# A change to a kernel

A Trainium2 kernel in Tile for eight cores. Each change is traced through the code before it is run; then its result is given, and at the end why.

## The inputs

From the reference program:

~~~python
D_MODEL = 1024
BATCH = 1
SEQ = 1024
DEPTH = 1
N_MEM = 256
MIX_WIDTH = D_MODEL
POOL_WIDTH = MIX_WIDTH // 2
POOL_GROUPS = 4
POOL_GROUP_DIM = POOL_WIDTH // POOL_GROUPS
POOL_WINDOWS = (2, 4, 8, 16)
GLA_VALUE_WIDTH = MIX_WIDTH - POOL_WIDTH
GLA_KEY_WIDTH = GLA_VALUE_WIDTH // 2
GLA_HEADS = 4
GLA_DK = GLA_KEY_WIDTH // GLA_HEADS
GLA_DV = GLA_VALUE_WIDTH // GLA_HEADS
GLA_GATE_RANK = 16
GLA_GATE_NORMALIZER = 16.0
GLA_CHUNK = 64
OFF_Q = POOL_WIDTH
OFF_K = OFF_Q + GLA_KEY_WIDTH
OFF_V = OFF_K + GLA_KEY_WIDTH
OFF_G = OFF_V + GLA_VALUE_WIDTH
OFF_R = OFF_G + GLA_GATE_RANK
IN_PROJ_WIDTH = OFF_R + GLA_VALUE_WIDTH
XATTN_HEADS = 4
XATTN_HEAD_DIM = D_MODEL // XATTN_HEADS
D_FF = 2816
CONV_WIDTH = 3
EPS = 1e-6
kernel_name = 'hybrid_pool_gla_memxattn_convffn'
_drawn_inputs = setup_float32
def setup_float32(seed: int = 0) -> dict:
    key = jax.random.key(0)
    ks = jax.random.split(key, 24)
    f32 = jnp.float32
    L = DEPTH
    def nrm(k, shape, scale):
        return jax.random.normal(k, shape, f32) * scale
    def gain(k, shape):
        return 1.0 + 0.05 * jax.random.normal(k, shape, f32)
    return {
        'x': jax.random.normal(ks[0], (BATCH, SEQ, D_MODEL), f32),
        'mem': jax.random.normal(ks[1], (BATCH, N_MEM, D_MODEL), f32),
        'norm_mix_w': gain(ks[2], (L, D_MODEL)),
        'w_in': nrm(ks[3], (L, D_MODEL, IN_PROJ_WIDTH), D_MODEL ** -0.5),
        'pool_w': nrm(ks[4], (L, POOL_GROUPS, POOL_GROUP_DIM, POOL_GROUP_DIM), POOL_GROUP_DIM ** -0.5),
        'pool_scale': 0.5 + 0.05 * jax.random.normal(ks[5], (L, POOL_WIDTH), f32),
        'gk_w2': nrm(ks[6], (L, GLA_GATE_RANK, GLA_KEY_WIDTH), GLA_GATE_RANK ** -0.5),
        'gk_b': nrm(ks[7], (L, GLA_KEY_WIDTH), 0.1),
        'gla_norm_w': gain(ks[8], (L, GLA_DV)),
        'w_out': nrm(ks[9], (L, MIX_WIDTH, D_MODEL), MIX_WIDTH ** -0.5),
        'norm_xattn_w': gain(ks[10], (L, D_MODEL)),
        'norm_mem_w': gain(ks[11], (L, D_MODEL)),
        'xattn_wq': nrm(ks[12], (L, D_MODEL, D_MODEL), D_MODEL ** -0.5),
        'xattn_wkv': nrm(ks[13], (L, D_MODEL, 2 * D_MODEL), D_MODEL ** -0.5),
        'xattn_wo': nrm(ks[14], (L, D_MODEL, D_MODEL), D_MODEL ** -0.5),
        'norm_ffn_w': gain(ks[15], (L, D_MODEL)),
        'ffn_w_up': nrm(ks[16], (L, D_MODEL, 2 * D_FF), D_MODEL ** -0.5),
        'ffn_conv_w': nrm(ks[17], (L, CONV_WIDTH, 2 * D_FF), CONV_WIDTH ** -0.5),
        'ffn_conv_b': nrm(ks[18], (L, 2 * D_FF), 0.01),
        'ffn_w_down': nrm(ks[19], (L, D_FF, D_MODEL), D_FF ** -0.5),
        'norm_final_w': gain(ks[20], (D_MODEL,)),
    }
def setup_float32(seed=0):
    import zlib
    import numpy as np
    out = dict(_drawn_inputs(seed))
    spreads = {}
    factors = {'gk_b': 3.033,
     'norm_xattn_w': 8.0,
     'norm_mem_w': 7.453,
     'ffn_conv_b': 48.639,
     'norm_ffn_w': 8.0}
    for name, (base, spread) in spreads.items():
        noise = np.random.default_rng([zlib.crc32(name.encode()), seed]).standard_normal(out[name].shape)
        drawn = base * np.exp(spread * noise) if base else spread * noise
        out[name] = __import__('jax').numpy.asarray(drawn.astype(out[name].dtype))
    for name, factor in factors.items():
        out[name] = (out[name] * factor).astype(out[name].dtype)
    return out
def setup_inputs():
    return {k: jnp.asarray(v).astype(jnp.bfloat16) for k, v in setup_float32(0).items()}
~~~

## The kernel

This version passes the check below.

~~~python
import ml_dtypes
import numpy as np
import concourse.bass as bass
from concourse import mybir
from concourse.libnrt import PhysicalAddress, get_dma_mask_from_physical, logical_to_physical_core_id
BF = mybir.dt.bfloat16
F32 = mybir.dt.float32
HF = mybir.dt.float16
U16 = mybir.dt.uint16
AF = mybir.ActivationFunctionType
ALU = mybir.AluOpType
AX = mybir.AxisListType
EPS = 1e-6
def input_shard_spec():
    ab = ("core_a", "core_b")
    return {
        "x": (None, ab, None),
        "mem": (None, "hbm", None),
        "pool_w": (None, "hbm", None, None),
        "pool_scale": (None, "hbm"),
        "gk_w2": (None, None, "hbm"),
        "gk_b": (None, "hbm"),
        "xattn_wq": (None, None, ab),
        "xattn_wo": (None, ab, None),
        "ffn_w_down": (None, "hbm", None),
    }
def _tables():
    shared = np.zeros((128, 384), np.float32)
    shared[:, 0:128] = np.eye(128)
    shared[:, 128:256] = 1.0 / 128
    j = np.arange(128)[:, None]
    i = np.arange(128)[None, :]
    shared[:, 256:384] = (i >= j)
    core = np.zeros((8, 128, 1032), np.float32)
    for c in range(8):
        p, s = c // 2, c % 2
        for jj in range(2):
            w = (2, 4, 8, 16)[2 * s + jj]
            base = jj * 512
            cnt = np.minimum(np.arange(128) + 1, w) if p == 0 else np.full(128, w)
            band = ((i >= j) & (i - j < w)).astype(np.float32)
            core[c, :, base:base + 128] = band / cnt[None, :] - np.eye(128)
            core[c, :, base + 128:base + 256] = band / w - np.eye(128)
            if p > 0:
                hr = np.arange(128)[:, None]
                halo = ((hr < 16) & (i - (hr - 16) < w)).astype(np.float32)
                core[c, :, base + 256:base + 384] = halo / w
            prev = (i - (j - 128) < w).astype(np.float32)
            core[c, :, base + 384:base + 512] = prev / w
        for t in range(3):
            core[c, :, 1024 + t] = 1.0 if t < p else 0.0
    return shared.astype(ml_dtypes.bfloat16), core.astype(np.float16)
def kernel(tc, ins, outs):
    nc = tc.nc
    out = outs[0]
    POOL = mybir.EngineType.Pool
    groups = [list(range(8))]
    sh_np, core_np = _tables()
    sh_d = nc.inline_tensor(sh_np, name="shared_tab")
    core_d = nc.inline_tensor(core_np, name="core_tab")
    pid = nc.sync.partition_id()
    pidV = nc.vector.partition_id()
    pidP = nc.gpsimd.partition_id()
    pidT = nc.tensor.partition_id()
    p256 = (pid // 2) * 256
    s = pid % 2
    def peer(arm, fn):
        lg = arm.logical
        r = lg % 8
        ph = logical_to_physical_core_id(lg - r + fn(r), arm.node_id_4, trn_type="TRN2")
        pa = PhysicalAddress.from_phys(ph)
        return r, pa, get_dma_mask_from_physical(arm.pa.phys, ph)
    with tc.sbuf_pool(name="sb", bufs=1) as sb, tc.sbuf_pool(name="wk", bufs=2) as wk, \
            tc.psum_pool(name="ps", bufs=8) as pp:
        def bank(dt=F32, n=512, name="bank"):
            return pp.tile([128, n], dt, name=name, tag="bank")
        share = {"PT": "mn", "rst": "kdz", "wdA": "win", "wdB": "wout", "x3": "x1", "h3s": "wqT", "h3T": "hT", "x2": "xt", "z_snd": "A_c",
                 "fin": "V_c", "h2T": "memT", "nfx": "wqq", "t0": "er", "P": "memt", "g_ph": "gT", "y_snd": "vp", "z_snd": "A_c"}
        def T(shape, dt, name):
            return sb.tile(shape, dt, name=name, tag=share.get(name, name))
        g_st = T([128, 8, 130], HF, "g_st")
        g_A = T([128, 8, 1024], HF, "g_A")
        g_V = T([128, 8, 1024], HF, "g_V")
        r_y = T([128, 1024], HF, "r_y")
        r_h = T([128, 1024], HF, "r_h")
        g_halo = T([128, 8, 16], HF, "g_halo")
        r_z = T([128, 1024], BF, "r_z")
        g_ph = T([128, 8, 256], HF, "g_ph")
        g_o = g_A[:].bitcast(BF)
        x2d = ins["x"][0]
        xt = T([128, 2, 1024], BF, "xt")
        sh = T([128, 384], BF, "sh")
        ct = T([128, 1032], HF, "ct")
        vra = T([32, 128], BF, "vra")
        vrb = T([32, 128], BF, "vrb")
        vrow = T([128, 128], BF, "vrow")
        sTm = T([128, 2, 2, 128], HF, "sTm")
        win = T([128, 8, 1040], BF, "win")
        wout = T([128, 4, 1024], BF, "wout")
        memt = T([128, 1024], BF, "memt")
        wkk = T([128, 8, 256], BF, "wkk")
        wvv = T([128, 8, 256], BF, "wvv")
        wqq = T([128, 8, 256], BF, "wqq")
        woo = T([128, 2, 1024], BF, "woo")
        poolw = T([128, 2, 128], BF, "poolw")
        gkw = T([16, 128], BF, "gkw")
        wup = T([128, 8, 2816], BF, "wup")
        nfw = T([128, 1024], BF, "nfw")
        nc.gpsimd.memset(vra[:], 0.0)
        nc.gpsimd.memset(sTm[:], 0.0)
        nc.gpsimd.memset(vrb[:], 0.0)
        epst = T([128, 1], F32, "epst")
        nc.gpsimd.memset(epst[:], EPS)
        c40 = T([128, 1], F32, "c40")
        nc.gpsimd.memset(c40[:], 40.0)
        def vec(dst, row, ap, eng):
            n = ap.shape[0] // 128
            eng.dma_start(out=dst[row:row + n, :], in_=ap.rearrange("(j f) -> j f", f=128))
        w_in = ins["w_in"][0]
        nc.gpsimd.memset(vrow[:], 0.0)
        def wload(dst, off, n):
            return nc.sync.dma_start(out=dst, in_=w_in[:, bass.ds(off, n)].rearrange("(k p) n -> p k n", p=128))
        for t in range(2):
            (nc.sync, nc.scalar)[t].dma_start(out=xt[:, t, :], in_=x2d[t * 128:(t + 1) * 128, :])
        nc.scalar.dma_start(out=sh[:], in_=sh_d[:, :])
        nc.scalar.preload_act_table_set("natural_log_exp_and_others")
        vec(vra, 0, ins["norm_mix_w"][0], nc.sync)
        vec(vra, 8, ins["gk_b"][0], nc.sync)
        vec(vra, 16, ins["norm_mem_w"][0], nc.sync)
        nc.sync.dma_start(out=win[:, :, 256:272], in_=w_in[:, 1536:1552].rearrange("(k p) n -> p k n", p=128))
        nc.sync.dma_start(out=wqq[:], in_=ins["xattn_wq"][0].rearrange("(k p) n -> p k n", p=128))
        nc.gpsimd.dma_start(out=gkw[:], in_=ins["gk_w2"][0])
        vec(vrb, 0, ins["norm_xattn_w"][0], nc.gpsimd)
        vec(vrb, 8, ins["gla_norm_w"][0], nc.gpsimd)
        vec(vrb, 9, ins["pool_scale"][0], nc.gpsimd)
        sP = pidP % 2
        vec(vrow, 24, ins["norm_ffn_w"][0], nc.gpsimd)
        for h in range(2):
            for t in range(3):
                vec(vrow, 36 + t * 22 + h * 11, ins["ffn_conv_w"][0, t, bass.ds(sP * 1408 + h * 2816, 1408)], nc.gpsimd)
            vec(vrow, 36 + 66 + h * 11, ins["ffn_conv_b"][0, bass.ds(sP * 1408 + h * 2816, 1408)], nc.gpsimd)
        wkv = ins["xattn_wkv"][0]
        wload(win[:, :, 128:256], s * 128 + 768, 128)
        wload(win[:, :, 272:528], s * 256 + 1024, 256)
        wload(win[:, :, 0:128], s * 128 + 512, 128)
        wload(win[:, :, 528:784], s * 256, 256)
        nc.sync.dma_start(out=memt[:], in_=ins["mem"][0])
        wload(win[:, :, 784:1040], s * 256 + 1552, 256)
        nc.sync.dma_start(out=wkk[:], in_=wkv[:, bass.ds(p256, 256)].rearrange("(k p) n -> p k n", p=128))
        nc.sync.dma_start(out=ct[:], in_=core_d[bass.ds(pid, 1), :, :].rearrange("o p f -> p (o f)"))
        nc.sync.dma_start(out=poolw[:], in_=ins["pool_w"][0].rearrange("g c d -> c g d"))
        w_out = ins["w_out"][0]
        def after(inst, on, cls="Sync"):
            tc.add_manual_dep(inst.ins, on.ins.name, mybir.DependencyInfo(getattr(mybir.DependencyClass, cls), mybir.DependencyReason.DATA), reason="order")
        w_up = ins["ffn_w_up"][0]
        def wup_load(i, on, ks=slice(0, 8)):
            hoff = (i // 2) * 384
            n = min(384, 1408 - hoff)
            h = i % 2
            d = nc.sync.dma_start(out=wup[:, ks, h * 1408 + hoff:h * 1408 + hoff + n],
                                  in_=w_up[:, bass.ds(s * 1408 + h * 2816 + hoff, n)].rearrange("(k p) n -> p k n", p=128)[:, ks, :])
            after(d, on)
        ident = sh[:, 0:128]
        ones = sh[:, 128:256]
        mask = sh[:, 256:384]
        def mm(o, l, r, st, sp):
            return nc.tensor.matmul(o, lhsT=l, rhs=r, start=st, stop=sp, skip_group_check=True)
        def warm(rhs, n):
            pj = bank(name="pj")
            for i in range(n):
                mm(pj[:], rhs[:, 0:128], rhs, True, True)
            return pj
        pj0 = warm(sTm[:].rearrange("p a b c -> p (a b c)"), 7)
        mm(pj0[:, 0:128], sTm[:, 0, 0, :], sTm[:, 0, bass.ds(pidT % 2, 1), :].rearrange("p o f -> p (o f)"), True, True)
        pva = bank(BF, 32, "pva")
        ca = T([128, 32], F32, "ca")
        def bc(ap, shape):
            return ap.unsqueeze(2).to_broadcast(shape)
        def rms_sq(x_ap, on_act):
            junk = sb.tile([128, 1024], BF, name="junk")
            ss = wk.tile([128, 1], F32, name="ss")
            if on_act:
                nc.scalar.activation(junk[:], x_ap, AF.Square, accum_out=ss[:])
            else:
                nc.vector.tensor_tensor_reduce(junk[:], x_ap, x_ap, 1.0, 0.0, ALU.mult, ALU.add, ss[:])
            return ss
        rsx = T([128, 2], F32, "rsx")
        def rms_rs(ss, rs=None):
            rs = wk.tile([128, 1], F32, name="rs") if rs is None else rs
            nc.scalar.activation(rs[:], ss[:], AF.Ln, scale=1.0 / 1024, bias=epst[:])
            nc.scalar.activation(rs[:], rs[:], AF.Exp, scale=-0.5)
            return rs
        def rms(x_ap, xn_ap, nrow, on_act, last=False):
            junk = sb.tile([128, 1024], BF, name="junk")
            ss = wk.tile([128, 1], F32, name="ss")
            if on_act:
                nc.scalar.activation(junk[0:nrow, :], x_ap, AF.Square, accum_out=ss[0:nrow, :])
            else:
                nc.vector.tensor_tensor_reduce(junk[0:nrow, :], x_ap, x_ap, 1.0, 0.0, ALU.mult, ALU.add, ss[0:nrow, :])
            rs = wk.tile([128, 1], F32, name="rs")
            nc.scalar.activation(rs[0:nrow, :], ss[0:nrow, :], AF.Ln, scale=1.0 / 1024, bias=epst[0:nrow, :])
            i = nc.scalar.activation(rs[0:nrow, :], rs[0:nrow, :], AF.Exp, scale=-0.5)
            nc.vector.tensor_scalar(xn_ap, x_ap, rs[0:nrow, :], None, ALU.mult)
            return i
        identh = T([128, 128], HF, "identh")
        sV = pidV % 2
        sT_ = pidT % 2
        prevV = (pidV + 6) % 8
        scr = T([128, 4], F32, "scr")
        nc.vector.tensor_copy(scr[:, 0:1], sTm[:, 0, 0, bass.ds(sV, 1)])
        nc.vector.tensor_copy(scr[:, 1:2], sTm[:, 0, 0, bass.ds(prevV, 1)])
        def transposes2(src):
            ps = [bank(HF, 640, "pta"), bank(HF, 384, "ptb")]
            for k in range(8):
                o, kk = (ps[0], k) if k < 5 else (ps[1], k - 5)
                nc.tensor.transpose(o[:, kk * 128:(kk + 1) * 128], src[:, k * 128:(k + 1) * 128], identh[:])
            return [p[:].rearrange("p (k r) -> p k r", r=128) for p in ps]
        def transposes(src, nrow, dt=HF):
            ident = identh[:] if dt == HF else sh[:, 0:128]
            ps = bank(dt, 1024, "pt")
            for k in range(8):
                nc.tensor.transpose(ps[:, k * 128:k * 128 + nrow], src[0:nrow, k * 128:(k + 1) * 128], ident[0:nrow, 0:nrow])
            return ps[:].rearrange("p (k r) -> p k r", k=8)
        ORD = {mybir.EngineType.PE, mybir.EngineType.Activation, mybir.EngineType.DVE}
        order = tc.manual_schedule(engines=ORD)
        order.__enter__()
        hT = T([128, 8, 256], HF, "hT")
        hR = hT[:]
        mn = T([128, 1024], HF, "mn")
        xns = [wk.tile([128, 1024], HF, name="xn") for _ in range(2)]
        sx = [wk.tile([128, 4], F32, name="ssh") for _ in range(2)]
        for t in range(2):
            jk = sb.tile([128, 1024], BF, name="junk")
            nc.scalar.activation(jk[:, 0:512], xt[:, t, 0:512], AF.Square, accum_out=sx[t][:, 0:1])
            nc.vector.tensor_tensor_reduce(jk[:, 512:1024], xt[:, t, 512:1024], xt[:, t, 512:1024], 1.0, 0.0, ALU.mult, ALU.add, sx[t][:, 1:2])
            nc.vector.tensor_scalar(sx[t][:, 2:3], sx[t][:, 1:2], 1.0 / 1024, EPS, ALU.mult, ALU.add)
        nc.vector.tensor_copy(identh[:], ident)
        nc.tensor.transpose(pva[:], vra[:], ident[0:32, 0:32])
        psx = []
        for t in range(2):
            r = rsx[:, t:t + 1]
            nc.scalar.activation(r, sx[t][:, 0:1], AF.Ln, scale=1.0 / 1024, bias=sx[t][:, 2:3])
            nc.scalar.activation(r, r, AF.Exp, scale=-0.5)
            nc.vector.tensor_scalar(xns[t][:], xt[:, t, :], r, None, ALU.mult)
            psx.append(transposes2(xns[t][:]))
        nc.vector.tensor_copy(ca[:], pva[:])
        wqT = T([128, 2, 1024], BF, "wqT")
        pw = [bank(BF, 1024, "pw") for _ in range(2)]
        for e in range(2):
            for k in range(8):
                nc.tensor.transpose(pw[e][:, k * 128:(k + 1) * 128], wqq[:, k, e * 128:(e + 1) * 128], ident)
        for t in range(2):
            ts = slice(t * 128, (t + 1) * 128)
            nc.vector.tensor_tensor(hT[:, 0:5, ts], psx[t][0], bc(ca[:, 0:5], [128, 5, 128]), ALU.mult)
            for k in range(5, 8):
                nc.scalar.mul(hT[:, k, ts], psx[t][1][:, k - 5, :], ca[:, k:k + 1])
        pg = bank(name="pg")
        for b in range(2):
            for k in range(8):
                mm(pg[:, b * 16:(b + 1) * 16], hR[:, k, b * 128:(b + 1) * 128], win[:, k, 256:272], k == 0, k == 7)
        glr = T([128, 2, 16], HF, "glr")
        nc.scalar.copy(glr[:], pg[:, 0:32].rearrange("p (b f) -> p b f", b=2))
        pglT = bank(HF, 256, "pglT")
        for b in range(2):
            nc.tensor.transpose(pglT[0:16, b * 128:(b + 1) * 128], glr[:, b, :], identh[:])
        gl = T([16, 256], HF, "gl")
        nc.scalar.copy(gl[:], pglT[0:16, :])
        for e in range(2):
            nc.vector.tensor_copy(wqT[:, e, :], pw[e][:])
        pgk = bank(name="pgk")
        pqk = bank(name="pqk")
        def mm_k(ks):
            for k in ks:
                mm(pqk[:, 256:512], win[:, k, 128:256], hR[:, k, :], k == 0, k == 7)
        mm_k(range(4))
        mm(pgk[:, 0:256], gkw[:], gl[:], True, True)
        mm_k(range(4, 8))
        vp = T([128, 2, 512], HF, "vp")
        pvv = bank(name="pvv")
        psm = bank(HF, 1024, "pt")
        for b in range(2):
            for k in range(8):
                mm(pvv[:, b * 256:(b + 1) * 256], hR[:, k, b * 128:(b + 1) * 128], win[:, k, 272:528], k == 0, k == 7)
        za = T([128, 256], F32, "za")
        zm = T([128, 256], F32, "zm")
        nc.scalar.activation(za[:], pgk[:, 0:256], AF.Abs, bias=ca[:, 8:9])
        nc.vector.tensor_scalar(zm[:], pgk[:, 0:256], ca[:, 8:9], 0.0, ALU.add, ALU.min)
        nc.scalar.activation(za[:], za[:], AF.Exp, scale=-1.0)
        nc.scalar.activation(za[:], za[:], AF.Ln, bias=1.0)
        lg = T([128, 256], F32, "lg")
        nc.vector.tensor_tensor(lg[:], zm[:], za[:], ALU.subtract)
        zero = T([128, 128], F32, "zero")
        nc.gpsimd.memset(zero[:], 0.0)
        G = T([128, 256], F32, "G")
        bss = [slice(b * 128, (b + 1) * 128) for b in range(2)]
        for b in range(2):
            nc.vector.tensor_tensor_scan(G[:, bss[b]], zero[:], lg[:, bss[b]], 0.0, ALU.add, ALU.add)
        gs = T([128, 6], F32, "gs")
        G2 = G[:].rearrange("p (b r) -> p b r", b=2)
        nc.vector.tensor_scalar(gs[:, 2:4], G2[:, :, 127], 1.0 / 16, None, ALU.mult)
        nc.vector.tensor_scalar(gs[:, 0:2], G2[:, :, 63], 1.0 / 16, None, ALU.mult)
        nc.vector.tensor_scalar(gs[:, 4:6], G2[:, :, 63], -1.0 / 16, None, ALU.mult)
        ee = T([128, 256], F32, "ee")
        ef = T([128, 256], F32, "ef")
        efz = T([128, 256], F32, "efz")
        eq = T([128, 256], F32, "eq")
        ek = T([128, 256], F32, "ek")
        for b in range(2):
            nc.scalar.activation(ee[:, bss[b]], G[:, bss[b]], AF.Exp, scale=-1.0 / 16, bias=gs[:, 2 + b:3 + b])
        nc.scalar.copy(vp[:, :, 0:256], pvv[:].rearrange("p (b n) -> p b n", b=2))
        nc.scalar.activation(ef[:], G[:], AF.Exp, scale=1.0 / 16)
        dec = [ef[:, b * 128 + 127:b * 128 + 128] for b in range(2)]
        ke = T([128, 256], HF, "ke")
        nc.vector.tensor_tensor(ke[:], pqk[:, 256:512], ee[:], ALU.mult)
        ptk = bank(HF, 512, "ptk")
        pq = bank(name="pq")
        for k in range(8):
            mm(pq[:, 0:256], win[:, k, 0:128], hR[:, k, :], k == 0, k == 7)
        pvo = bank(name="pvo")
        def mm_pool(b, ks):
            for k in ks:
                mm(pvo[:, b * 256:(b + 1) * 256], hR[:, k, b * 128:(b + 1) * 128], win[:, k, 528:784], k == 0, k == 7)
        mm_pool(0, range(2))
        for b in range(2):
            nc.tensor.transpose(ptk[:, bss[b]], ke[:, bss[b]], identh[:])
        pvb = ptk[:, 256:288].bitcast(BF)
        nc.tensor.transpose(pvb, vrb[:], ident[0:32, 0:32])
        ker = T([128, 256], HF, "ker")
        nc.vector.tensor_copy(ker[:], ptk[:, 0:256])
        st = T([128, 130], HF, "st")
        nc.vector.tensor_scalar(st[:, 128:130], dec[0].to_broadcast([128, 2]), dec[1], None, ALU.mult)
        nc.vector.tensor_copy(efz[:, 0:128], ef[:, 0:128])
        cb_ = T([128, 32], F32, "cb_")
        nc.vector.tensor_copy(cb_[:], pvb)
        cx = T([128, 8], F32, "cx")
        nc.vector.tensor_scalar(cx[:], cb_[:, 0:8], 1.0 / 16, None, ALU.mult)
        r0 = T([128, 6], F32, "r0")
        nc.vector.tensor_copy(r0[:, 0:1], rsx[:, bass.ds(sV, 1)])
        nc.vector.reciprocal(r0[:, 1:2], r0[:, 0:1])
        nc.vector.tensor_scalar(r0[:, 4:5], r0[:, 0:1], r0[:, 0:1], EPS, ALU.mult, ALU.mult)
        nc.vector.tensor_copy(r0[:, 5:6], rsx[:, bass.ds(1 - sV, 1)])
        diag0 = T([128, 128], HF, "diag0")
        nc.vector.tensor_scalar(diag0[:], identh[:], r0[:, 1:2], None, ALU.mult)
        mm_pool(0, range(2, 8))
        pkv = bank(name="pkv")
        for b in range(2):
            mm(pkv[:, b * 256:(b + 1) * 256], ker[:, bss[b]], vp[:, b, 0:256], True, True)
        mm_pool(1, range(8))
        for b in range(2):
            nc.scalar.activation(ek[:, bss[b]], G[:, bss[b]], AF.Exp, scale=-1.0 / 16, bias=gs[:, b:b + 1])
        sqm = rms_sq(memt[:], True)
        kv0 = T([128, 128], F32, "kv0")
        kvl = T([128, 2, 128], HF, "kvl")
        nc.gpsimd.memset(kvl[:], 0.0)
        hss = [slice(h * 64, (h + 1) * 64) for h in range(2)]
        for h in range(2):
            nc.scalar.copy(kv0[hss[h], :], pkv[hss[h], h * 128:(h + 1) * 128])
        for h in range(2):
            st_i = nc.vector.scalar_tensor_tensor(st[hss[h], 0:128], kv0[hss[h], :], ef[hss[h], 255:256], pkv[hss[h], 256 + h * 128:384 + h * 128], ALU.mult, ALU.add)
        rm = rms_rs(sqm)
        nc.scalar.copy(vp[:, :, 256:512], pvo[:].rearrange("p (b n) -> p b n", b=2))
        for b in range(2):
            nc.scalar.activation(eq[:, bss[b]], G[:, bss[b]], AF.Exp, scale=1.0 / 16, bias=gs[:, 4 + b:5 + b])
        nc.scalar.activation(efz[:, 128:256], G[:, 128:256], AF.Exp, scale=1.0 / 16, bias=gs[:, 2:3])
        after(nc.sync.dma_start(out=wvv[:], in_=wkv[:, bass.ds(p256 + 1024, 256)].rearrange("(k p) n -> p k n", p=128)), st_i)
        after(nc.sync.dma_start(out=wout[:, 0:2, :], in_=w_out[bass.ds(s * 256, 256), :].rearrange("(k p) n -> p k n", p=128)), st_i)
        memT = T([128, 8, 128], HF, "memT")
        with tc.collective(replica_groups=groups, sems=22,
                           shared_outs=[g_st[:], g_A[:], g_V[:], r_y[:], r_h[:], g_halo[:], r_z[:], g_ph[:]]) as cc:
            s_st, s_A, s_V, s_y, s_h, s_halo, s_z, s_ph, s_A2, s_V2, s_A3, *s_og = cc.sems
            def bcast(dst, src, sem):
                inc = cc.remote_dma_broadcast_einops(dst, src, remote_sem=sem, repeat="R p f -> S p R f")
                cc.wait_inc(sem, inc, acquire=[dst])
            def to_partner(dst, src, sem):
                for arm in tc.SwitchCoreId([POOL], n=256):
                    r, pa, m = peer(arm, lambda q: q ^ 1)
                    assert m == 0xFFFF
                    cc.remote_dma(dst, src, remote_sem=sem, pid=pa.pnc, routing_id=pa.rid, dma_engine_mask=m)
                cc.wait_inc(sem, 16, acquire=[dst])
            bcast(g_st[:], st[:], s_st)
            bcast(g_ph[0:16, :, :], vp[112:128, 1, 256:512], s_ph)
            nc.vector.tensor_scalar(mn[:], memt[:], rm[:], None, ALU.mult)
            pr = bank(name="pr")
            for h in range(2):
                if h == 1:
                    for k in range(8):
                        nc.tensor.transpose(psm[:, k * 128:(k + 1) * 128], mn[:, k * 128:(k + 1) * 128], identh[:])
                for k in range(8):
                    mm(pr[:, h * 256:(h + 1) * 256], win[:, k, 784 + h * 128:912 + h * 128], hR[:, k, :], k == 0, k == 7)
            kdz = T([128, 2, 256], F32, "kdz")
            nc.gpsimd.memset(kdz[:], 0.0)
            qsz = T([128, 2, 256], HF, "qsz")
            nc.gpsimd.memset(qsz[:], 0.0)
            qd = T([128, 256], F32, "qd")
            qs = T([128, 128], HF, "qs")
            for h in range(2):
                nc.vector.tensor_tensor(kdz[hss[h], h, :], pqk[hss[h], 256:512], ek[hss[h], :], ALU.mult)
            for k in range(8):
                nc.scalar.mul(memT[:, k, :], psm[:, k * 128:(k + 1) * 128], ca[:, 16 + k:17 + k])
            nc.vector.scalar_tensor_tensor(qd[:], pq[:, 0:256], 0.125, eq[:], ALU.mult, ALU.mult)
            ppl = bank(name="ppl")
            for g in range(2):
                ps_g = slice(256 + g * 128, 256 + (g + 1) * 128)
                b0 = g * 512
                mm(ppl[:, g * 256:g * 256 + 128], vp[:, 0, ps_g], ct[:, b0:b0 + 128], g == 0, False)
                mm(ppl[:, g * 256 + 128:g * 256 + 256], vp[:, 1, ps_g], ct[:, b0 + 128:b0 + 256], False, False)
                mm(ppl[:, g * 256 + 128:g * 256 + 256], vp[:, 0, ps_g], ct[:, b0 + 384:b0 + 512], False, False)
            psT = bank(name="psT")
            for h in range(2):
                for b in range(2):
                    c0 = (h * 2 + b) * 128
                    mm(psT[:, c0:c0 + 128], kdz[:, h, bss[b]].bitcast(mybir.dt.float32r), qd[:, bss[b]].bitcast(mybir.dt.float32r), True, True)
            for h in range(2):
                nc.vector.scalar_tensor_tensor(qsz[hss[h], h, :], pq[hss[h], 0:256], 0.125, efz[hss[h], :], ALU.mult, ALU.mult)
            er = T([128, 512], F32, "er")
            nc.scalar.activation(er[:], pr[:], AF.Relu, bias=c40[:])
            mcol = T([128, 4], F32, "mcol")
            nc.vector.tensor_copy(mcol[:], ct[:, 1024:1028])
            co = [None, None, mcol[:, 2:3]]
            qst = T([128, 3, 512], HF, "qst")
            qf = qsz[:].rearrange("p a b -> p (a b)")
            nc.vector.tensor_scalar(qst[:, 2, :], qf, co[2], None, ALU.mult)
            dm = T([128, 8], F32, "dm")
            gsv = g_st[:].rearrange("p (a t) f -> p t a f", t=2)
            got_st = nc.vector.tensor_copy(dm[:, 0:3], gsv[:, bass.ds(sV, 1), 0:3, 128].rearrange("p t a -> p (t a)"))
            after(nc.sync.dma_start(out=wout[:, 2:4, :], in_=w_out[bass.ds(s * 256 + 512, 256), :].rearrange("(k p) n -> p k n", p=128)), got_st)
            after(nc.sync.dma_start(out=woo[:], in_=ins["xattn_wo"][0].rearrange("(k p) n -> p k n", p=128)), got_st)
            wup_load(0, got_st, slice(0, 4))
            nc.vector.scalar_tensor_tensor(dm[:, 0:3], dm[:, 0:3], -1.0, mcol[:, 0:3], ALU.add, ALU.mult)
            nc.vector.tensor_scalar(dm[:, 0:3], dm[:, 0:3], 1.0, None, ALU.add)
            nc.vector.tensor_scalar(dm[:, 5:6], mcol[:, 1:2], dm[:, 2:3], None, ALU.mult)
            nc.vector.tensor_scalar(dm[:, 4:5], mcol[:, 0:1], dm[:, 1:2], dm[:, 2:3], ALU.mult, ALU.mult)
            co[0], co[1] = dm[:, 4:5], dm[:, 5:6]
            for t in (1, 0):
                nc.vector.tensor_scalar(qst[:, t, :], qf, co[t], None, ALU.mult)
            nc.vector.copy_predicated(sTm[:].rearrange("p h b i -> p (h b) i"), mask.bitcast(U16).unsqueeze(1).to_broadcast([128, 4, 128]),
                                      psT[:].rearrange("p (a i) -> p a i", a=4))
            nc.vector.scalar_tensor_tensor(qs[:], pq[:, 128:256], 0.125, ef[:, 128:256], ALU.mult, ALU.mult)
            for h in range(2):
                nc.gpsimd.tensor_copy(kvl[hss[h], h, :], kv0[hss[h], :])
            nc.scalar.activation(er[:], er[:], AF.Exp, scale=-1.0, bias=c40[:])
            nc.scalar.activation(er[:], er[:], AF.Ln, bias=1.0)
            def proj_mem(name, w):
                pk = bank(name="pk")
                for e in range(2):
                    for k in range(8):
                        mm(pk[:, e * 128:(e + 1) * 128], w[:, k, e * 128:(e + 1) * 128], memT[:, k, :], k == 0, k == 7)
                t = T([128, 2, 128], HF, name)
                return t, pk
            kT, pkk = proj_mem("kT", wkk)
            po = bank(name="po")
            for t in (2, 1, 0):
                for h in range(2):
                    mm(po[:, h * 256:(h + 1) * 256], g_st[:, bass.ds(2 * t + sT_, 1), 0:128].rearrange("p o f -> p (o f)"), qst[:, t, h * 256:(h + 1) * 256], t == 2 and h == 0, False)
            for h in range(2):
                mm(po[:, h * 256 + 128:h * 256 + 256], kvl[:, h, :], qs[:], False, False)
            for h in range(2):
                for b in range(2):
                    c0 = (h * 2 + b) * 128
                    mm(po[:, c0:c0 + 128], vp[:, b, h * 128:(h + 1) * 128], sTm[:, h, b, :], False, h == 1 and b == 1)
            o2 = T([128, 512], BF, "o2")
            nc.scalar.activation(o2[:], po[:], AF.Square)
            nc.scalar.activation(er[:], er[:], AF.Exp, scale=-1.0)
            ph = T([128, 256], HF, "ph")
            nc.gpsimd.memset(ph[:], 0.0)
            nc.vector.tensor_copy(ph[0:16, :], g_ph[0:16, bass.ds(prevV, 1), :].rearrange("p o f -> p (o f)"))
            og = T([128, 512], BF, "og")
            for g in range(2):
                mm(ppl[:, g * 256:g * 256 + 128], ph[:, g * 128:(g + 1) * 128], ct[:, g * 512 + 256:g * 512 + 384], False, g == 1)
            plT = T([128, 512], HF, "plT")
            nc.vector.tensor_copy(kT[:].rearrange("p a b -> p (a b)"), pkk[:, 0:256])
            nc.vector.tensor_copy(plT[:], ppl[:])
            A_c = T([128, 1024], HF, "A_c")
            def a_mm(hf):
                pA = bank(name="pA")
                for k4 in range(4):
                    k = hf * 4 + k4
                    for e in range(2):
                        mm(pA[:, k4 * 128:(k4 + 1) * 128], wqT[:, e, k * 128:(k + 1) * 128], kT[:, e, :], e == 0, e == 1)
                return pA
            def a_ev(k0, k1, pA):
                n = k1 - k0
                o = (k0 % 4) * 128
                nc.vector.tensor_tensor(A_c[:, k0 * 128:k1 * 128].rearrange("p (k m) -> p k m", k=n),
                                        pA[:, o:o + n * 128].rearrange("p (k m) -> p k m", k=n), bc(cx[:, k0:k1], [128, n, 128]), ALU.mult)
            pA0 = a_mm(0)
            pms = bank(name="pms")
            mm(pms[:], ones, o2[:], True, True)
            pmx = bank(name="pmx")
            for g in range(2):
                mm(pmx[:, g * 256:(g + 1) * 256], poolw[:, g, :], plT[:, g * 256:(g + 1) * 256], True, True)
            feat = T([128, 4, 256], HF, "feat")
            gate = T([128, 512], F32, "gate")
            nc.vector.scalar_tensor_tensor(gate[:], pr[:], cb_[:, 8:9], er[:], ALU.mult, ALU.mult)
            nc.vector.tensor_tensor(og[:], po[:], gate[:], ALU.mult)
            rst = T([128, 512], F32, "rst")
            nc.scalar.activation(rst[:], pms[:], AF.Ln, bias=epst[:])
            nc.scalar.mul(feat[:, 0, :], pmx[:, 0:256], cb_[:, 9:10])
            nc.scalar.mul(feat[:, 1, :], pmx[:, 256:512], cb_[:, 10:11])
            rsh = T([128, 512], HF, "rsh")
            nc.scalar.activation(rsh[:], rst[:], AF.Exp, scale=-0.5)
            a_ev(0, 2, pA0)
            bcast(g_A[:, :, 0:256], A_c[:, 0:256], s_A)
            nc.vector.tensor_tensor(feat[:, 2:4, :].rearrange("p a b -> p (a b)"), og[:], rsh[:], ALU.mult)
            pA1 = a_mm(1)
            pys = [bank(name="pys") for _ in range(4)]
            def wout_mm(i, fs):
                off = (1 - sT_) if i < 2 else sT_
                for f in fs:
                    mm(pys[i][:], feat[:, f, bass.ds(off * 128, 128)], wout[:, f, (i % 2) * 512:(i % 2) * 512 + 512], f == 0 and i < 2, f == 3 and i < 2)
            for n in range(2):
                mm(pys[2 + n][:], ident, xt[:, bass.ds(sT_, 1), n * 512:n * 512 + 512].rearrange("p o f -> p (o f)"), True, False)
            y_snd = T([128, 1024], HF, "y_snd")
            for n in range(2):
                wout_mm(n, (0, 1))
            for n in range(2):
                wout_mm(n, (2, 3))
                if n == 0:
                    nc.vector.tensor_scalar(y_snd[:, 0:512], pys[0][:], r0[:, 5:6], None, ALU.mult)
                else:
                    nc.scalar.mul(y_snd[:, 512:1024], pys[1][:], r0[:, 5:6])
            a_ev(2, 4, pA0)
            a_ev(4, 8, pA1)
            to_partner(r_y[:], y_snd[:], s_y)
            bcast(g_A[:, :, 256:640], A_c[:, 256:640], s_A2)
            bcast(g_A[:, :, 640:1024], A_c[:, 640:1024], s_A3)
            hsl = [slice(n * 512, (n + 1) * 512) for n in range(2)]
            xr = pys[2:4]
            for n in range(2):
                wout_mm(2 + n, (0, 1, 2, 3))
            xs = wk.tile([128, 1024], HF, name="xn")
            hn = wk.tile([128, 1024], HF, name="xn")
            junk = sb.tile([128, 1024], BF, name="junk")
            ss = wk.tile([128, 4], F32, name="ssh")
            nc.scalar.mul(xs[:, hsl[0]], xr[0][:], r0[:, 0:1])
            nc.vector.tensor_scalar(xs[:, hsl[1]], xr[1][:], r0[:, 0:1], None, ALU.mult)
            vT, pkv_ = proj_mem("vT", wvv)
            nc.scalar.copy(vT[:].rearrange("p a b -> p (a b)"), pkv_[:, 0:256])
            pv = bank(BF, 128, "pv")
            nc.tensor.transpose(pv[:], vrow[:], ident)
            h2T = T([128, 8, 128], HF, "h2T")
            def ev_h2(n, p):
                if n == 0:
                    nc.vector.tensor_copy(h2T[:, 0:4, :], p)
                else:
                    nc.scalar.copy(h2T[:, 4:8, :], p)
            for n in range(2):
                nc.vector.tensor_tensor(hn[:, hsl[n]], r_y[:, hsl[n]], xs[:, hsl[n]], ALU.add)
            cv = T([128, 128], F32, "cv")
            nc.vector.tensor_copy(cv[:], pv[:])
            V_c = T([128, 1024], HF, "V_c")
            def v_mm(n):
                pV = bank(name="pV")
                for e in range(2):
                    mm(pV[:], vT[:, e, :], woo[:, e, hsl[n]], e == 0, e == 1)
                return pV
            def h2_T(n):
                pt = bank(HF, 512, "pt2")
                for k in range(4):
                    nc.tensor.transpose(pt[:, k * 128:(k + 1) * 128], hn[:, n * 512 + k * 128:n * 512 + (k + 1) * 128], identh[:])
                ev_h2(n, pt[:].rearrange("p (k r) -> p k r", k=4))
            pV0 = v_mm(0)
            nc.scalar.copy(V_c[:, hsl[0]], pV0[:])
            bcast(g_V[:, :, hsl[0]], V_c[:, hsl[0]], s_V)
            h2_T(0)
            h2_T(1)
            pV1 = v_mm(1)
            nc.vector.tensor_copy(V_c[:, hsl[1]], pV1[:])
            bcast(g_V[:, :, hsl[1]], V_c[:, hsl[1]], s_V2)
            for n in range(2):
                nc.scalar.activation(junk[:, hsl[n]], hn[:, hsl[n]], AF.Square, accum_out=ss[:, n:n + 1])
            nc.vector.tensor_scalar(ss[:, 2:3], ss[:, 0:1], 1.0 / 1024, r0[:, 4:5], ALU.mult, ALU.add)
            nc.scalar.activation(r0[:, 2:3], ss[:, 1:2], AF.Ln, scale=1.0 / 1024, bias=ss[:, 2:3])
            nc.scalar.activation(r0[:, 3:4], r0[:, 2:3], AF.Exp, scale=-0.5)
            rf = r0[:, 3:4]
            nrf = T([128, 1], F32, "nrf")
            nc.vector.tensor_scalar(nrf[:], rf, -1.0, None, ALU.mult)
            psc = [bank(n=256, name="psc") for _ in range(4)]
            for ks in ((0, 2), (2, 5), (5, 8)):
                for h in range(4):
                    for k in range(*ks):
                        i = mm(psc[h][:].rearrange("p (c m) -> p c m", c=2), h2T[:, k, :], g_A[:, h * 2:(h + 1) * 2, k * 128:(k + 1) * 128], k == 0, k == 7)
                if ks[0] == 0:
                    nfx = T([128, 1024], BF, "nfx")
                    after(nc.sync.dma_start(out=nfx[:], in_=ins["norm_ffn_w"][0].partition_broadcast(128)), i)
                    wup_load(0, i, slice(4, 8))
                    for c in range(1, 3):
                        wup_load(c, i)
            nmx = [T([128, 1], F32, "nmx%d" % h) for h in range(4)]
            sm = [T([128, 1], F32, "sm%d" % h) for h in range(4)]
            rsm = [T([128, 1], F32, "rsm%d" % h) for h in range(4)]
            P = T([128, 1024], HF, "P")
            PT = T([128, 8, 128], HF, "PT")
            def p_exp(h):
                src = psc[h][:]
                nc.vector.tensor_scalar(junk[:, h * 256:(h + 1) * 256], src, nrf[:], None, ALU.mult, ALU.min, accum_out=nmx[h][:])
                nc.scalar.activation(P[:, h * 256:(h + 1) * 256], src, AF.Exp, scale=rf, bias=nmx[h][:], accum_out=sm[h][:])
            def p_scale(h):
                Ph = P[:, h * 256:(h + 1) * 256]
                nc.vector.reciprocal(rsm[h][:], sm[h][:])
                nc.vector.tensor_scalar(Ph, Ph, rsm[h][:], None, ALU.mult)
            def p_T(h):
                pt = bank(HF, 256, "pt3")
                for m in range(2):
                    nc.tensor.transpose(pt[:, m * 128:(m + 1) * 128], P[:, h * 256 + m * 128:h * 256 + (m + 1) * 128], identh[:])
                (nc.vector.tensor_copy if h % 2 == 0 else nc.scalar.copy)(PT[:, 2 * h:2 * h + 2, :].rearrange("p a b -> p (a b)"), pt[:])
            def p_V(h, n):
                for c in range(2 * h, 2 * h + 2):
                    mm(xr[n][:], PT[:, c, :], g_V[:, c, hsl[n]], False, False)
            for n in range(2):
                mm(xr[n][:], diag0[:], r_y[:, hsl[n]], False, False)
            p_exp(0)
            p_exp(1)
            p_exp(2)
            p_scale(0)
            p_exp(3)
            p_scale(1)
            p_T(0)
            p_T(1)
            p_V(0, 0)
            p_scale(2)
            p_T(2)
            p_V(1, 0)
            p_V(2, 0)
            p_scale(3)
            p_T(3)
            p_V(0, 1)
            p_V(3, 0)
            p_V(1, 1)
            p_V(2, 1)
            p_V(3, 1)
            warm(xt[:, 0, 0:512], 6)
            h3s = T([128, 8, 128], HF, "h3s")
            hl = T([128, 8, 2], HF, "hl")
            hn = wk.tile([128, 1024], HF, name="xn")
            junk = sb.tile([128, 1024], BF, name="junk")
            ss = wk.tile([128, 4], F32, name="ssh")
            rs = wk.tile([128, 1], F32, name="rs")
            diag = T([128, 128], HF, "diag")
            for n in range(2):
                nc.scalar.activation(junk[:, hsl[n]], xr[n][:], AF.Square, accum_out=ss[:, n:n + 1])
            nc.vector.scalar_tensor_tensor(hn[:, hsl[0]], xr[0][:], r0[:, 0:1], nfx[:, hsl[0]], ALU.mult, ALU.mult)
            nc.vector.tensor_scalar(ss[:, 2:3], ss[:, 0:1], 1.0 / 1024, EPS, ALU.mult, ALU.add)
            nc.vector.scalar_tensor_tensor(hn[:, hsl[1]], xr[1][:], r0[:, 0:1], nfx[:, hsl[1]], ALU.mult, ALU.mult)
            nc.scalar.activation(rs[:], ss[:, 1:2], AF.Ln, scale=1.0 / 1024, bias=ss[:, 2:3])
            nc.scalar.activation(rs[:], rs[:], AF.Exp, scale=-0.5)
            nc.vector.tensor_scalar(diag[:], identh[:], rs[:], r0[:, 1:2], ALU.mult, ALU.mult)
            for n in (2, 3, 0, 1):
                pt = bank(n=256, name="pt4")
                for k in range(2):
                    mm(pt[:, k * 128:(k + 1) * 128], hn[:, n * 256 + k * 128:n * 256 + (k + 1) * 128], diag[:], True, True)
                (nc.scalar.copy, nc.vector.tensor_copy)[n % 2](h3s[:, 2 * n:2 * n + 2, :].rearrange("p k r -> p (k r)"), pt[:])
            hlc = nc.scalar.copy(hl[:], h3s[:, :, 126:128])
            order.__exit__(None, None, None)
            to_partner(r_h[:], h3s[:].rearrange("p a b -> p (a b)"), s_h)
            bcast(g_halo[:], hl[:].rearrange("p a b -> p (a b)"), s_halo)
            h3T = T([128, 8, 132], HF, "h3T")
            gh = T([128, 9, 8, 2], HF, "gh")
            nc.gpsimd.memset(gh[:, 0, :, :], 0.0)
            nc.vector.tensor_copy(gh[:, 1:9, :, :], g_halo[:].rearrange("p c (k t) -> p c k t", t=2))
            pairV = (pidV // 2) * 2
            nc.vector.tensor_copy(h3T[:, :, 130:132], gh[:, bass.ds(pidV, 1), :, :].rearrange("p o k t -> p (o k) t"))
            nc.vector.tensor_copy(h3T[:, :, 0:2], gh[:, bass.ds(pairV + 1 - pidV % 2, 1), :, :].rearrange("p o k t -> p (o k) t"))
            got_h = nc.vector.tensor_copy(h3T[:, :, 2:130], r_h[:].rearrange("p (k r) -> p k r", k=8))
            for c in range(3, 8):
                wup_load(c, got_h)
            wd = ins["ffn_w_down"][0].rearrange("(k p) n -> p k n", p=128)
            wdA = T([128, 8, 1024], BF, "wdA")
            wdB = T([128, 3, 1024], BF, "wdB")
            after(nc.sync.dma_start(out=wdA[:, 0:4, :], in_=wd[:, 0:4, :]), got_h)
            after(nc.sync.dma_start(out=wdA[:, 4:8, :], in_=wd[:, 4:8, :]), got_h)
            after(nc.sync.dma_start(out=wdB[:], in_=wd[:, 8:11, :]), got_h)
            after(nc.sync.dma_start(out=nfw[:], in_=ins["norm_final_w"][:].partition_broadcast(128)), got_h)
            def wdn(j, ns):
                return wdA[:, j, ns] if j < 8 else wdB[:, j - 8, ns]
            after(nc.scalar.preload_act_table_set("silu_and_others"), hlc, "NoSync")
            gT = T([128, 11, 2, 128], BF, "gT")
            NF = 3
            pus = {}
            def up_own(j):
                for h in range(2):
                    pu = pus[j, h] = bank(name="pu")
                    for k in (4, 5, 6, 7, 0, 1, 2, 3):
                        mm(pu[:, 132:260], wup[:, k, h * 1408 + j * 128:h * 1408 + (j + 1) * 128], h3s[:, k, :], k == 4, k == 3)
            for j in range(NF):
                up_own(j)
            for j in range(11):
                acc = []
                if j >= NF:
                    up_own(j)
                for h in range(2):
                    pu = pus[j, h]
                    for k in range(8):
                        mm(pu[:, 0:132], wup[:, k, h * 1408 + j * 128:h * 1408 + (j + 1) * 128], h3T[:, k, :], k == 0, k == 7)
                    u = pu[:, 0:260].rearrange("p (a r) -> p a r", a=2)
                    cb = 36 + h * 11 + j
                    a = wk.tile([128, 2, 128], F32, name="acc%d" % h)
                    nc.scalar.activation(a[:], u[:, :, 2:130], AF.Identity, scale=cv[:, cb + 44:cb + 45], bias=cv[:, cb + 66:cb + 67])
                    nc.vector.scalar_tensor_tensor(a[:], u[:, :, 1:129], cv[:, cb + 22:cb + 23], a[:], ALU.mult, ALU.add)
                    nc.vector.scalar_tensor_tensor(a[:], u[:, :, 0:128], cv[:, cb:cb + 1], a[:], ALU.mult, ALU.add)
                    acc.append(a)
                sg = wk.tile([128, 2, 128], BF, name="sg")
                last_silu = nc.scalar.activation(sg[:], acc[0][:], AF.Silu)
                nc.vector.tensor_tensor(gT[:, j, :, :], sg[:], acc[1][:], ALU.mult)
            after(nc.scalar.preload_act_table_set("natural_log_exp_and_others"), last_silu, "NoSync")
            z_snd = T([128, 1024], BF, "z_snd")
            for n in range(2):
                ns = slice(n * 512, (n + 1) * 512)
                pz = bank(name="pz")
                for j in range(11):
                    mm(pz[:], gT[:, j, 0, :], wdn(j, ns), j == 0, j == 10)
                nc.scalar.copy(z_snd[:, ns], pz[:])
            to_partner(r_z[:], z_snd[:], s_z)
            for n in range(2):
                for j in range(11):
                    mm(xr[n][:], gT[:, j, 1, :], wdn(j, hsl[n]), False, False)
                if n == 1:
                    mm(xr[n][:], ident, r_z[:, hsl[n]], False, True)
            fin = T([128, 1024], BF, "fin")
            junk = sb.tile([128, 1024], BF, name="junk")
            ss = wk.tile([128, 4], F32, name="ssh")
            rs = wk.tile([128, 1], F32, name="rs")
            t0 = T([128, 512], F32, "t0")
            nc.vector.tensor_tensor(t0[:], xr[0][:], r_z[:, hsl[0]], ALU.add)
            nc.scalar.activation(junk[:, hsl[0]], t0[:], AF.Square, accum_out=ss[:, 0:1])
            nc.scalar.activation(junk[:, hsl[1]], xr[1][:], AF.Square, accum_out=ss[:, 1:2])
            nc.vector.tensor_tensor(t0[:], t0[:], nfw[:, hsl[0]], ALU.mult)
            nc.vector.tensor_scalar(ss[:, 2:3], ss[:, 0:1], 1.0 / 1024, EPS, ALU.mult, ALU.add)
            nc.scalar.activation(rs[:], ss[:, 1:2], AF.Ln, scale=1.0 / 1024, bias=ss[:, 2:3])
            nc.scalar.activation(rs[:], rs[:], AF.Exp, scale=-0.5)
            nc.vector.scalar_tensor_tensor(fin[:, hsl[1]], xr[1][:], rs[:], nfw[:, hsl[1]], ALU.mult, ALU.mult)
            nc.scalar.mul(fin[:, hsl[0]], t0[:], rs[:])
            for arm in tc.SwitchCoreId([POOL], n=256):
                r, pa, m = peer(arm, lambda q: 0)
                def send(sl, sem):
                    cc.remote_dma(g_o[:, r, sl], fin[:, sl], remote_sem=sem, pid=pa.pnc, routing_id=pa.rid, dma_engine_mask=m)
                if r >= 4:
                    for n in range(2):
                        send(hsl[n], s_og[3 + 2 * (r - 4) + n])
                elif r != 0:
                    send(slice(0, 1024), s_og[r - 1])
                else:
                    for q in range(1, 8):
                        ph_ = logical_to_physical_core_id(arm.logical + q, arm.node_id_4, trn_type="TRN2")
                        cnt = bin(get_dma_mask_from_physical(ph_, arm.pa.phys)).count("1")
                        if q < 4:
                            cc.wait_inc(s_og[q - 1], cnt, acquire=[g_A[:, q, :]])
                        else:
                            for n in range(2):
                                cc.wait_inc(s_og[3 + 2 * (q - 4) + n], cnt, acquire=[g_A[:, q, hsl[n]]])
        o3 = out.rearrange("b (r p) f -> p r (b f)", r=8)
        full = slice(0, 1024)
        with tc.If(pid == 0):
            nc.sync.dma_start(out=o3[:, 0, :], in_=fin[:])
            for q, sl in [(1, full), (4, hsl[0]), (2, full)] + [(q, hsl[0]) for q in (6, 5, 7)] + [(3, full)] + [(q, hsl[1]) for q in (4, 6, 5, 7)]:
                nc.sync.dma_start(out=o3[:, q, sl], in_=g_o[:, q, sl])
~~~

## The check

Each version is built for the chip and then run in the instruction-level simulator with its race detector on. The run must end, and the outputs must be finite and agree with the reference within bounds. A version can fail by a data race, a semaphore race, a deadlock, NaN or inf, wrong values, a read of memory that it has not written, or a refusal by the build. The simulator fills memory that was never written with NaN and refuses most reads of bytes that still belong to an earlier tile. Tile gives a tile its slot at its first write; tiles of one tag take their slots in the order in which the code first writes them, while other ready work may be reordered; a deadlock over slots is found when the kernel is built. The race detector takes semaphore waits and drains, with what follows from them, as order. Queue order serves between TensorE's matmuls and transposes, except in the row-tile case below; on another engine it does not order a compute instruction's write after an earlier compute instruction's read, whatever the distance. It also counts as data races, when nothing orders them, two engines on one PSUM bank and 32-partition quadrant, reads included; two matmuls from different row tiles of one tiling mode into one bank and quadrant; and two Pool instructions in which different Q7 cores both read or both write the same 16 partitions, the cores being counted from each operand's start partition. A wait on an engine's compute instruction covers its earlier compute instructions. Most reads of SBUF or PSUM bytes last written under another tensor's name are refused, padding included.

## Change 1, to the kernel above

~~~diff
--- before.py
+++ after.py
@@ -83,7 +83,10 @@
         g_V = T([128, 8, 1024], HF, "g_V")
         r_y = T([128, 1024], HF, "r_y")
         r_h = T([128, 1024], HF, "r_h")
-        g_halo = T([128, 8, 16], HF, "g_halo")
+        gh = T([128, 6, 16], HF, "gh")
+        g_halo = gh[:, 3, :]
+        g_free = T([128, 8, 2], HF, "g_free")
+        nc.gpsimd.memset(gh[:, 2, :], 0.0)
         r_z = T([128, 1024], BF, "r_z")
         g_ph = T([128, 8, 256], HF, "g_ph")
         g_o = g_A[:].bitcast(BF)
@@ -365,9 +368,9 @@
         after(nc.sync.dma_start(out=wvv[:], in_=wkv[:, bass.ds(p256 + 1024, 256)].rearrange("(k p) n -> p k n", p=128)), st_i)
         after(nc.sync.dma_start(out=wout[:, 0:2, :], in_=w_out[bass.ds(s * 256, 256), :].rearrange("(k p) n -> p k n", p=128)), st_i)
         memT = T([128, 8, 128], HF, "memT")
-        with tc.collective(replica_groups=groups, sems=22,
-                           shared_outs=[g_st[:], g_A[:], g_V[:], r_y[:], r_h[:], g_halo[:], r_z[:], g_ph[:]]) as cc:
-            s_st, s_A, s_V, s_y, s_h, s_halo, s_z, s_ph, s_A2, s_V2, s_A3, *s_og = cc.sems
+        with tc.collective(replica_groups=groups, sems=23,
+                           shared_outs=[g_st[:], g_A[:], g_V[:], r_y[:], r_h[:], g_halo, g_free[:], r_z[:], g_ph[:]]) as cc:
+            s_st, s_A, s_V, s_y, s_h, s_halo, s_z, s_ph, s_A2, s_V2, s_A3, s_free, *s_og = cc.sems
             def bcast(dst, src, sem):
                 inc = cc.remote_dma_broadcast_einops(dst, src, remote_sem=sem, repeat="R p f -> S p R f")
                 cc.wait_inc(sem, inc, acquire=[dst])
@@ -652,16 +655,28 @@
                 (nc.scalar.copy, nc.vector.tensor_copy)[n % 2](h3s[:, 2 * n:2 * n + 2, :].rearrange("p k r -> p (k r)"), pt[:])
             hlc = nc.scalar.copy(hl[:], h3s[:, :, 126:128])
             order.__exit__(None, None, None)
-            to_partner(r_h[:], h3s[:].rearrange("p a b -> p (a b)"), s_h)
-            bcast(g_halo[:], hl[:].rearrange("p a b -> p (a b)"), s_halo)
+            for arm in tc.SwitchCoreId([POOL], n=256):
+                r, pa, m = peer(arm, lambda q: q ^ 1)
+                cc.remote_dma(r_h[:], h3s[:].rearrange("p a b -> p (a b)"), remote_sem=s_h, pid=pa.pnc, routing_id=pa.rid, dma_engine_mask=m)
+                if r % 2:
+                    for t in range(2):
+                        r, pa, m = peer(arm, lambda q: (q + 1 + t) % 8)
+                        n = bin(m).count("1")
+                        for o in range(0, 16, n):
+                            cc.remote_dma(gh[:, 3, o:o + n], hl[:].rearrange("p a b -> p (a b)")[:, o:o + n], remote_sem=s_halo, pid=pa.pnc, routing_id=pa.rid, dma_engine_mask=m)
+            cc.wait_inc(s_h, 16, acquire=[r_h[:]])
+            cc.wait_inc(s_halo, 16, acquire=[g_halo])
+            bcast(g_free[:], hl[:, 0, :], s_free)
             h3T = T([128, 8, 132], HF, "h3T")
-            gh = T([128, 9, 8, 2], HF, "gh")
-            nc.gpsimd.memset(gh[:, 0, :, :], 0.0)
-            nc.vector.tensor_copy(gh[:, 1:9, :, :], g_halo[:].rearrange("p c (k t) -> p c k t", t=2))
-            pairV = (pidV // 2) * 2
-            nc.vector.tensor_copy(h3T[:, :, 130:132], gh[:, bass.ds(pidV, 1), :, :].rearrange("p o k t -> p (o k) t"))
-            nc.vector.tensor_copy(h3T[:, :, 0:2], gh[:, bass.ds(pairV + 1 - pidV % 2, 1), :, :].rearrange("p o k t -> p (o k) t"))
+            first = (pidV // 2 + 3) // 4 + (pidV % 2) * 2
+            for i in range(2):
+                nc.gpsimd.tensor_copy(gh[:, i, :], hl[:].rearrange("p k t -> p (k t)"))
+                nc.gpsimd.tensor_copy(gh[:, 4 + i, :].rearrange("p (k t) -> p k t", t=2), r_h[:].rearrange("p (k r) -> p k r", k=8)[:, :, 126:128])
+            for i in range(2):
+                nc.vector.tensor_copy(h3T[:, :, i * 130:i * 130 + 2], gh[:, bass.ds(first + 2 * i, 1), :].rearrange("p o (k t) -> p (o k) t", t=2))
             got_h = nc.vector.tensor_copy(h3T[:, :, 2:130], r_h[:].rearrange("p (k r) -> p k r", k=8))
+            freed = T([128, 16], HF, "freed")
+            nc.gpsimd.tensor_copy(freed[:], g_free[:].rearrange("p c t -> p (c t)"))
             for c in range(3, 8):
                 wup_load(c, got_h)
             wd = ins["ffn_w_down"][0].rearrange("(k p) n -> p k n", p=128)
~~~

### Trace

1. The diff, hunk by hunk.
 - Hunk 1: `g_halo` becomes row 3 of a new `gh` [128,6,16] HF, allocated early under tag "gh". `g_free` [128,8,2] is new. Pool zeroes `gh[:, 2, :]`.
 - Hunk 2: `sems` goes from 22 to 23, `s_free` is added, and `shared_outs` lists `g_halo` (a row) and `g_free`.
 - Hunk 3: the `r_h` send moves into an open-coded switch. Odd cores send `hl` to two cores on `s_halo`. Then come waits on `s_h` and `s_halo`, and a broadcast into `g_free` on `s_free`. The old 9-row `gh` goes. Pool fills rows 0, 1, 4 and 5; VectorE picks rows by `first`; `freed` is written by Pool.

2. Semaphore count. Names before `*s_og` were 11, so 22-11 = 11 remained. Now 12 names and 23-12 = 11. The highest index used is 3 + 2*3 + 1 = 10, so all eleven exist.

3. Which halo each core needs. The old code had row c+1 holding core c's tail. Columns 130:132 took row `pidV`, the tail of core pid-1 (zero for core 0). Columns 0:2 took row `pairV + 1 - pidV % 2`: for an even core its own tail, for an odd core that of pairV-1 (zero for core 1).

4. New selection, `first = (pidV // 2 + 3) // 4 + (pidV % 2) * 2`.
 - Core 0: 3//4 = 0, rows 0 and 2: own, zero. Correct.
 - Core 1: 0+2 = 2, rows 2 and 4: zero, partner's tail. Correct.
 - Core 4: (2+3)//4 = 1, rows 1 and 3: own, remote. Correct if remote is core 3.
 - Core 7: (3+3)//4 = 1, plus 2 = 3, rows 3 and 5: remote, partner. Correct if remote is core 5.
 The largest row is 5 of 6, in bounds.

5. Who sends to row 3? `peer(arm, lambda q: (q + 1 + t) % 8)` runs under `if r % 2`. Core 1 sends to 2 and 3, core 3 to 4 and 5, core 5 to 6 and 7, core 7 to 0 and 1. So core 4 gets 3 and core 7 gets 5, as needed. Cores 0 and 1 get 7's tail and never select row 3. Every core has exactly one sender. The lambda is called at once, so late binding of `t` does no harm, and rebinding `r` gives the same `lg % 8`.

6. Does `s_halo` reach exactly 16? The gather in the passing code waits for `cnt`, the mask's bit count, per `remote_dma`. Here `n` is that count, and `range(0, 16, n)` issues 16/n copies of n columns, each adding n. With n=16: one copy, 16. With n=8: columns 0:8 and 8:16, 8+8. With n=4: four copies. All add to 16, from one sender, and the wait needs the total, so no partial set meets it. An n that does not divide 16 would overshoot; the mask function is not printed, so this stays an unseen point. The Trainium skill's DMA page says an intermediate value does not tell which bytes landed; only the total is awaited here.

7. `s_h`: one send to q^1 per core. The removed `assert m == 0xFFFF` held in the passing code for the same pairs, so the increment is 16 still.

8. Can waits circle? Each core issues both kinds of send before waiting on `s_h` and `s_halo`, and the sends need only its own `h3s` and `hl`. The `s_free` broadcast comes after those waits, and every core can reach it. No cycle.

9. Bytes in `gh`. Row 2 has the memset, rows 0 and 1 copies of `hl`, row 3 the remote data, rows 4 and 5 `r_h` columns 126:128 of each k. All six are written under the name `gh` before VectorE's reads, which may touch any row by register; Tile orders them after the Pool writes, and `acquire=[g_halo]` after the wait. The remote write touches only row 3 (32 bytes per partition), which no local instruction writes. Tag "gh" has no other tenant, so an early remote write lands on nothing live.

10. Operand shapes. `hl` flattened is 16 wide, as is a row; `r_h` sliced is [128,8,2] against a row viewed as (k t). `gh[:, ds, :]` rearranged is [128,8,2], into `h3T[:, :, 0:2]` and `h3T[:, :, 130:132]`; with 2:130 from `r_h`, all 132 columns are covered. Pool touches only SBUF, all from partition 0, so each Q7 core keeps its own partitions.

11. What did the removed all-to-all halo wait protect? The last gather writes core 0's `g_A` as `g_o`. Core 0 must have finished `psc`'s reads of `g_A`. The old halo wait proved that on every core. Without it, core 5 hears only from 4 and 3: would it write too early? `bcast(g_free[:], hl[:, 0, :], s_free)` replaces it: core 0's `hl` follows `h3s`, which follows `xr`, `PT`, `P` and all four `psc`. The receivers wait on `s_free`.

12. Is the wait before the final send on each sender? `fin` does not depend on `s_free` through data. But the wait and the sends are both on Pool, the wait is written earlier and is ready far earlier than `fin`, and the `freed` copy on Pool reads `g_free` behind it. A DMA issued by Pool after that wait is ordered by it. That a scheduler would move the wait past a z send and a gather hundreds of instructions later has no printed support.

13. Did the old wait also protect source buffers? `z_snd` reuses `A_c` (a broadcast source), and is now written after hearing from two cores only. The passing code has a like case: `y_snd` overwrites `vp[112:128, 1, 256:512]`, the source of the `g_ph` broadcast, with no message proving that the other cores received it; thus source reads must be tracked locally by the DMA's own completion. `z_snd` and `fin` rest on that same release. `g_ph`'s slot goes to `gT` only after the local `s_ph` wait, unchanged.

14. Space: `g_halo` 256 and old `gh` 288 bytes become 192 + 32 + 32. It shrinks.

15. Weighing. Values match for all eight cores, counts close, and the lost barrier is replaced. The riskiest new access is the gather's write into core 0's `g_A`; `bcast(g_free[:], hl[:, 0, :], s_free)` with its wait on Pool closes it. What remains open is builder behaviour with a row as a shared output and the mask's bit count. The forecast is a pass.

Verdict before the run: it passes the check (chance of passing: 77 in 100).

### Result

The version passed the check.

## Why change 1 passed

A near version failed with a data race:

~~~text
concourse.bass_interp.WorkerRaceCondition: Worker process crashed during simulation: 1 (exit code 1)
Worker 1 raised bass_rust.RaceCondition: Multi-core race on g_A_112: prior op issued by core 0, current op issued by core 7 (detected on core 0)
WRITE(g_A_112) without proper synchronization with prior op READ(g_A_112) which is core 0 PE instruction #496, but this WRITE is only synchronized with core 0 PE instructions through #482.
[cut]
~~~

From that version to this one:

~~~diff
--- before.py
+++ after.py
@@ -86,4 +86,5 @@
         gh = T([128, 6, 16], HF, "gh")
         g_halo = gh[:, 3, :]
+        g_free = T([128, 8, 2], HF, "g_free")
         nc.gpsimd.memset(gh[:, 2, :], 0.0)
         r_z = T([128, 1024], BF, "r_z")
@@ -368,7 +369,7 @@
         after(nc.sync.dma_start(out=wout[:, 0:2, :], in_=w_out[bass.ds(s * 256, 256), :].rearrange("(k p) n -> p k n", p=128)), st_i)
         memT = T([128, 8, 128], HF, "memT")
-        with tc.collective(replica_groups=groups, sems=22,
-                           shared_outs=[g_st[:], g_A[:], g_V[:], r_y[:], r_h[:], g_halo, r_z[:], g_ph[:]]) as cc:
-            s_st, s_A, s_V, s_y, s_h, s_halo, s_z, s_ph, s_A2, s_V2, s_A3, *s_og = cc.sems
+        with tc.collective(replica_groups=groups, sems=23,
+                           shared_outs=[g_st[:], g_A[:], g_V[:], r_y[:], r_h[:], g_halo, g_free[:], r_z[:], g_ph[:]]) as cc:
+            s_st, s_A, s_V, s_y, s_h, s_halo, s_z, s_ph, s_A2, s_V2, s_A3, s_free, *s_og = cc.sems
             def bcast(dst, src, sem):
                 inc = cc.remote_dma_broadcast_einops(dst, src, remote_sem=sem, repeat="R p f -> S p R f")
@@ -661,7 +662,10 @@
                     for t in range(2):
                         r, pa, m = peer(arm, lambda q: (q + 1 + t) % 8)
-                        cc.remote_dma(g_halo, hl[:].rearrange("p a b -> p (a b)"), remote_sem=s_halo, pid=pa.pnc, routing_id=pa.rid, dma_engine_mask=m)
+                        n = bin(m).count("1")
+                        for o in range(0, 16, n):
+                            cc.remote_dma(gh[:, 3, o:o + n], hl[:].rearrange("p a b -> p (a b)")[:, o:o + n], remote_sem=s_halo, pid=pa.pnc, routing_id=pa.rid, dma_engine_mask=m)
             cc.wait_inc(s_h, 16, acquire=[r_h[:]])
             cc.wait_inc(s_halo, 16, acquire=[g_halo])
+            bcast(g_free[:], hl[:, 0, :], s_free)
             h3T = T([128, 8, 132], HF, "h3T")
             first = (pidV // 2 + 3) // 4 + (pidV % 2) * 2
@@ -672,4 +676,6 @@
                 nc.vector.tensor_copy(h3T[:, :, i * 130:i * 130 + 2], gh[:, bass.ds(first + 2 * i, 1), :].rearrange("p o (k t) -> p (o k) t", t=2))
             got_h = nc.vector.tensor_copy(h3T[:, :, 2:130], r_h[:].rearrange("p (k r) -> p k r", k=8))
+            freed = T([128, 16], HF, "freed")
+            nc.gpsimd.tensor_copy(freed[:], g_free[:].rearrange("p c t -> p (c t)"))
             for c in range(3, 8):
                 wup_load(c, got_h)
~~~

The easiest place to break is the last gather, where a core's `cc.remote_dma(g_o[:, r, sl], ...)` overwrites core 0's `g_A` (`g_o` is its bitcast). Core 0's `psc` matmuls must have read it first. In the kernel before the change, the all-to-all `bcast(g_halo[:], ...)`, read whole by every core's VectorE copy into `gh`, proved that. Now only the odd cores send on `s_halo`, each to two cores, and core 0 sends nothing on it.

The near version had no substitute: core 7's write was synchronized with core 0's PE only through #482, while the read was #496, a `psc` matmul, since no other TensorE instruction reads `g_A`.

Two lines close it. `bcast(g_free[:], hl[:, 0, :], s_free)` sends every core a slice of `hl`, which core 0 writes after its PE work on `psc`. By the tools' rule its `cc.wait_inc` executes nothing by itself and holds no engine; later accesses to the acquired buffer wait. `nc.gpsimd.tensor_copy(freed[:], g_free[:]...)` is that access: Pool waits there for `s_free`, and Pool issues the gather sends later. A version with the broadcast but no `freed` copy was not run.

The split `s_halo` sends, 16/n copies adding n each, total 16 where n divides 16; the near version made one send on the same mask. That difference cannot remove the reported race, because core 0 makes no `s_halo` send. The simulator shows no chip behaviour.

The trace in hindsight. The forecast was right. Step 11 decided it by finding the barrier that the old halo broadcast supplied. Step 11's "The receivers wait on `s_free`" is false of the broadcast alone: its declaration makes no core wait before an instruction touches `g_free` or the kernel ends. Step 12's "the wait and the sends are both on Pool, the wait is written earlier" is false for the same reason; the only Pool wait comes from the `freed` copy, which that step did name as an extra. Step 15's "with its wait on Pool closes it" repeats the error. Step 8 makes it too: the declared waits do not hold the `s_free` broadcast back, and only odd cores, not each core, issue both kinds of send; its conclusion that there is no cycle stands. Steps 6 and 12 left open the unprinted mask function and the scheduler's order on Pool; the pass settles both for this build in the simulator.

To carry over. When an all-to-all exchange is narrowed, look for remote writes that relied on it as proof that a peer had finished reading. When a token broadcast replaces it, check that the engine that issues those writes reads the token first, or is ordered by waits after an instruction that reads it, because `cc.wait_inc` by default only declares the count.
